# A change to a kernel

A Trainium2 kernel in Tile. Each change is traced through the code before it is run; then its result is given, and at the end why.

## The inputs

From the reference program:

~~~python
D_MODEL = 2048
BATCH = 1
SEQ = 512
DEPTH = 1
DEC_BATCH = 1
DEC_SEQ = 256
PAST_LEN = 128
MIX_WIDTH = D_MODEL
F_WIDTH = MIX_WIDTH // 2
F_GROUPS = 8
F_CH = F_WIDTH // F_GROUPS
A_WIDTH = MIX_WIDTH - F_WIDTH
HEAD_DIM = 64
N_Q_HEADS = A_WIDTH // HEAD_DIM
N_KV_HEADS = 4
GQA_GROUP = N_Q_HEADS // N_KV_HEADS
KV_WIDTH = N_KV_HEADS * HEAD_DIM
IN_WIDTH = F_WIDTH + A_WIDTH + 2 * KV_WIDTH
WINDOW = 128
BLOCK = 128
ROPE_THETA = 10000.0
D_FF = 4 * D_MODEL
EPS = 1e-6
NEG_INF = -1e30
kernel_name = "hymba_fnet_swa_encoder"
_drawn_inputs = setup_inputs
def setup_inputs(seed: int = 0) -> dict:
    key = jax.random.key(seed)
    ks = jax.random.split(key, 16)
    f32 = jnp.float32
    nrm = lambda k, shape, s: jax.random.normal(k, shape, f32) * s
    return {
        'x_prompt': nrm(ks[0], (BATCH, SEQ, D_MODEL), 1.0),
        'x_sample': nrm(ks[1], (DEC_BATCH, DEC_SEQ, D_MODEL), 1.0),
        'ln_mix_g': 1.0 + nrm(ks[2], (DEPTH, D_MODEL), 0.02),
        'w_in': nrm(ks[3], (DEPTH, D_MODEL, IN_WIDTH), D_MODEL ** -0.5),
        'w_fourier': nrm(ks[4], (DEPTH, F_GROUPS, F_CH, F_CH), F_CH ** -0.5),
        'attn_sink': nrm(ks[5], (DEPTH, N_Q_HEADS), 0.5),
        'out_norm_fourier_g': 1.0 + nrm(ks[6], (DEPTH, F_WIDTH), 0.02),
        'out_norm_attn_g': 1.0 + nrm(ks[7], (DEPTH, A_WIDTH), 0.02),
        'w_out': nrm(ks[8], (DEPTH, MIX_WIDTH, D_MODEL), MIX_WIDTH ** -0.5),
        'ln_mlp_g': 1.0 + nrm(ks[9], (DEPTH, D_MODEL), 0.02),
        'w_up': nrm(ks[10], (DEPTH, D_MODEL, D_FF), D_MODEL ** -0.5),
        'w_down': nrm(ks[11], (DEPTH, D_FF, D_MODEL), D_FF ** -0.5),
        'ln_final_g': 1.0 + nrm(ks[12], (D_MODEL,), 0.02),
    }
def setup_inputs(seed=0):
    import zlib
    import numpy as np
    out = dict(_drawn_inputs(seed))
    spreads = {}
    factors = {'attn_sink': 8.0,
     'out_norm_fourier_g': 5.141,
     'out_norm_attn_g': 5.351,
     'ln_mlp_g': 3.671,
     'ln_final_g': 2.914}
    for name, (base, spread) in spreads.items():
        noise = np.random.default_rng([zlib.crc32(name.encode()), seed]).standard_normal(out[name].shape)
        drawn = base * np.exp(spread * noise) if base else spread * noise
        out[name] = __import__('jax').numpy.asarray(drawn.astype(out[name].dtype))
    for name, factor in factors.items():
        out[name] = (out[name] * factor).astype(out[name].dtype)
    return out
~~~

## The kernel

This version passes the check below. Parts that the changes do not touch are left out, as marked.

~~~python
import heapq
import math
from contextlib import ExitStack
import numpy as np
import concourse.bass as bass
import concourse.tile as tile
from concourse import mybir
from concourse._compat import with_exitstack
F32 = mybir.dt.float32
F32R = mybir.dt.float32r
BF16 = mybir.dt.bfloat16
AF = mybir.ActivationFunctionType
ALU = mybir.AluOpType
AX = mybir.AxisListType
PSUM = bass.MemoryType.PSUM
DRAM = bass.MemoryType.DRAM
P = 128
D = 2048
SEQ = 512
DSEQ = 256
T = SEQ + DSEQ
NM = T // P
NK = D // P
DFF = 8192
NFF = DFF // P
FG = 8
NH = 16
NKV = 4
HD = 64
IN_W = 2560
EPS = 1e-6
HALF = T // 2
NEG = -1e30
@with_exitstack
def hybrid_encoder(ctx: ExitStack, tc: tile.TileContext, a: dict):
    nc = tc.nc
    ctx.enter_context(tc.manual_schedule(engines={mybir.EngineType.PE}))
    def f32(ap):
        return ap.bitcast(F32)
    cpool = ctx.enter_context(tc.tile_pool(name="cpool", bufs=1))
    wpool = ctx.enter_context(tc.tile_pool(name="wpool", bufs=1))
    dpool = ctx.enter_context(tc.tile_pool(name="dpool", bufs=1, space=DRAM))
    ident = cpool.tile([P, P], F32, tag="ident", name="ident")
    ones = cpool.tile([P, P], F32, tag="ones", name="ones")
    nc.vector.memset(ones[:], 1.0)
    mhalf = cpool.tile([P, 8], F32, tag="mhalf", name="mhalf")
    nc.vector.memset(mhalf[:], -0.5)
    def stat(name, w=NM):
        return cpool.tile([P, w], F32, tag=name, name=name)
    def split(hi, lo, src, scale=None):
        if scale is None:
            nc.scalar.activation(hi, src, AF.Copy)
            nc.vector.tensor_tensor(out=lo, in0=src, in1=f32(hi), op=ALU.subtract)
        else:
            nc.scalar.activation(hi, src, AF.Copy, scale=scale)
            nc.vector.scalar_tensor_tensor(
                out=lo, in0=src, scalar=scale, in1=f32(hi), op0=ALU.mult, op1=ALU.subtract
            )
    def wload(src, na, nb, pool=wpool, bufs=2):
        raw = pool.tile([P, na, nb], F32, tag="raw", name="raw", bufs=bufs)
        nc.sync.dma_start(raw[:], src)
        return raw
    def wsplit(raw, g=None):
        hi = wpool.tile(raw.shape, F32R, tag="wh", name="wh", bufs=4)
        lo = wpool.tile(raw.shape, F32R, tag="wl", name="wl", bufs=4)
        if g is None:
            split(hi[:], lo[:], raw[:])
        else:
            for i in range(raw.shape[1]):
                split(hi[:, i, :], lo[:, i, :], raw[:, i, :], g(i))
        return hi, lo
    def wpiece(src, na, nb, g=None):
        return wsplit(wload(src, na, nb), g)
    def rsqrt_of(out, ss, n, w, engine=nc.vector):
# ... lines 75 to 78 left out
    def x_rows(m):
        return a["x_prompt"][m * P : (m + 1) * P, :] if m < 4 else a["x_sample"][(m - 4) * P : (m - 3) * P, :]
# ... lines 81 to 83 left out
    w_out = a["w_out"].rearrange("(k p) c -> p k c", p=P)
    w_up = a["w_up"].rearrange("(k p) c -> p k c", p=P)
    w_down = a["w_down"].rearrange("(k p) c -> p k c", p=P)
    zf_d = [dpool.tile([P, T], F32, tag=f"zf{i}", name=f"zf{i}") for i in range(FG)]
# ... lines 88 to 95 stand in the diff
    g0 = cpool.tile([P, NK], F32, tag="g0", name="g0")
    gm = cpool.tile([P, NK], F32, tag="gm", name="gm")
    gcat = cpool.tile([P, NK], F32, tag="gcat", name="gcat")
    ss0, r0, r1, r2, rm, ry = (stat(x) for x in ("ss0", "r0", "r1", "r2", "rm", "ry"))
    ssx, ssy = stat("ssx", NM * 4), stat("ssy", NM * 4)
    def transpose4(ps, src):
        for i in range(4):
            nc.tensor.transpose(ps[:, i * P : (i + 1) * P], src[:, i * P : (i + 1) * P], ident[:])
    def scale_rows(tmp_pool, ps, g, bufs=None):
        tmp = tmp_pool.tile([P, 4, P], F32, tag="tmp", name="tmp", bufs=bufs)
        gb = g.rearrange("p (k o) -> p k o", o=1).to_broadcast([P, 4, P])
        nc.vector.tensor_tensor(out=tmp[:], in0=ps[:].rearrange("p (k t) -> p k t", k=4), in1=gb, op=ALU.mult)
        return tmp
    def transpose_scale_split(ps, tmp_pool, src, g, hi, lo, bufs=None):
        transpose4(ps, src)
        split(hi, lo, scale_rows(tmp_pool, ps, g, bufs)[:])
# ... lines 112 to 117 stand in the diff
        zp = ph.enter_context(tc.tile_pool(name="zp", bufs=2, reuse_waits="tile"))
        pp = ph.enter_context(tc.tile_pool(name="pp1", bufs=6, space=PSUM))
        hh, hl = [], []
        for j in range(4):
            hh.append(hp.tile([P, 4, T], F32R, tag=f"hh{j}", name=f"hh{j}"))
            hl.append(hp.tile([P, 4, T], F32R, tag=f"hl{j}", name=f"hl{j}"))
        rb = hp.tile([P, T], F32, tag="rb", name="rb")
        with tc.tile_pool(name="xp", bufs=2, reuse_waits="tile") as xp:
# ... lines 126 to 139 left out
            def v_proj(m, cut=NK):
                pv = pp.tile([P, 512], F32, tag="ps", name="pv")
# ... lines 142 to 165 left out
                pts = [pp.tile([P, 512], F32, tag="ps", name="pt") for _ in range(4)]
# ... lines 167 to 206 left out
        fp = fctx.enter_context(tc.tile_pool(name="fp", bufs=1, reuse_waits="tile"))
# ... lines 208 to 272 left out
        def stage2(g):
# ... lines 274 to 276 left out
            for out, terms in ((pe[:, 0:256], ((0, 0), (2, 2))), (pe[:, 256:512], ((1, 1), (3, 3))), (pz[:, 0:256], ((4, 0), (5, 2)))):
                for t, (s, w) in enumerate(terms):
                    for n, (l, r) in enumerate(((ah, tabh), (ah, tabl), (al, tabh))):
                        nc.tensor.matmul(out, l[:, s, :], r[:, w, :], start=(t == 0 and n == 0), stop=(t == 1 and n == 2))
            of = fp.tile([P, T], F32, tag="of", name="of")
            nc.scalar.copy(
                of[:, 0:512].rearrange("p (s two) -> p two s", two=2), pe[:].rearrange("p (two s) -> p two s", two=2)
            )
            nc.vector.tensor_scalar(out=of[:, 512:768], in0=pz[:, 0:256], scalar1=math.sqrt(2.0), scalar2=None, op0=ALU.mult)
            if g == 0:
                nc.gpsimd.tensor_tensor(out=ssf[:], in0=of[:], in1=of[:], op=ALU.mult)
            else:
# ... lines 289 to 296 stand in the diff
                nc.tensor.matmul(ps_r[:, m : m + 1], ssf[:, m * P : (m + 1) * P], ones[:, 0:1], start=True, stop=True)
            rsqrt_of(r1[:], ps_r[:, :NM], FG * P, NM)
            fctx.close()
        kt = {}
        def open_attention():
            kp = kt["kp"] = kctx.enter_context(tc.tile_pool(name="kp", bufs=1, side="right", reuse_waits="tile"))
            for name, shape, src in (
                ("mask", [P, 384], a["c_mask"]), ("cosr", [P, T], a["c_cos"]), ("sinr", [P, T], a["c_sin"]),
                ("sink", [P, NH], a["attn_sink"].partition_broadcast(P)),
            ):
                kt[name] = kp.tile(shape, F32, tag=name, name=name)
                nc.sync.dma_start(kt[name][:], src)
            kt["kdh"] = kp.tile([P, NKV, T], F32R, tag="kdh", name="kdh")
            kt["kdl"] = kp.tile([P, NKV, T], F32R, tag="kdl", name="kdl")
        def rotate(x, y, t0):
            shape = x.shape
            cb, sb = (
                kt[c][: shape[0], t0].rearrange("p (o t) -> p o t", o=1).to_broadcast(shape) for c in ("cosr", "sinr")
            )
            nc.gpsimd.tensor_tensor(out=y, in0=y, in1=sb, op=ALU.mult)
            nc.vector.tensor_tensor(out=x, in0=x, in1=cb, op=ALU.mult)
            nc.vector.tensor_tensor(out=x, in0=x, in1=y, op=ALU.add)
        def rows2(src, s):
            t0 = slice(s * HALF, (s + 1) * HALF)
            x, y = (kt["kp"].tile([P, 1, 512], F32, tag=c, name=c, bufs=n)[:, :, :HALF] for c, n in (("rx", 2), ("ry", 2)))
# ... lines 322 to 328 left out
        def keys(i, s):
            x, t0 = rows2(zk_d[i], s)
            kdh, kdl = kt["kdh"], kt["kdl"]
            for r in range(2):
                g, rs = 2 * i + r, slice(r * HD, (r + 1) * HD)
                for h in (slice(0, 64), slice(64, 128)):
                    nc.scalar.activation(kdh[h, g, t0], x[rs], AF.Copy)
                for h in (slice(0, 64), slice(64, 128)):
                    nc.vector.tensor_tensor(out=kdl[h, g, t0], in0=x[rs], in1=f32(kdh[rs, g, t0]), op=ALU.subtract)
        def queries(g, i, s):
# ... lines 339 to 378 stand in the diff
            todo.setdefault(piece, []).append(fn)
        for g in range(FG):
            p0 = 5.5 + 2 * g
            after(p0 - 1, lambda g=g: load_group(g))
            after(p0, lambda g=g: fold(g))
            for b in range(3):
                after(p0 + 1 + b // 2 * 0.5, lambda g=g, b=b: stage1(g, b))
            after(p0 + 2, lambda g=g: stage2(g))
        after(22.5, fourier_norm)
        after(23, open_attention)
        jobs = [lambda i=i, s=s: keys(i, s) for i in range(2) for s in range(2)]
        jobs += [lambda g=g, i=i, s=s: queries(g, i, s) for g in range(NKV - 1) for i in range(2) for s in range(2)]
# ... lines 391 to 397 stand in the diff
        for pair, c0 in enumerate([0, 256, 512, 768, 2048, 1024, 1280, 1536, 1792]):
            ps = [[pp.tile([P, 512], F32, tag="ps", name="pz") for _ in range(2)] for _ in range(2)]
            for j in range(4):
                wh, wl = wpiece(w_in[:, 4 * j : 4 * j + 4, c0 : c0 + 256], 4, 256)
                for c in range(2):
                    cs = slice(c * P, (c + 1) * P)
                    for i in range(4):
                        first, last = j == 0 and i == 0, j == 3 and i == 3
                        for w, h, n in ((wh, hh, 0), (wh, hl, 1), (wl, hh, 2)):
# ... lines 407 to 414 left out
                if j == 3:
                    for c in range(2):
                        zs = zp.tile([P, T], F32, tag="zs", name="zs")
                        for s in range(2):
                            hs = slice(s * HALF, (s + 1) * HALF)
                            nc.vector.tensor_tensor(out=zs[:, hs], in0=ps[c][s][:, :HALF], in1=rb[:, hs], op=ALU.mult)
                        nc.scalar.dma_start(dst[2 * pair + c], zs[:])
                for fn in todo.pop(piece, ()):
                    fn()
                piece += 1
        assert not todo
    out_ctx = ExitStack()
    op = out_ctx.enter_context(tc.tile_pool(name="op", bufs=1, reuse_waits="tile"))
    ofs = [[op.tile([P, FG, P], F32R, tag=f"of{c}{m}", name=f"of{c}{m}") for c in "hl"] for m in range(NM)]
    att = ExitStack()
# ... lines 430 to 633 stand in the diff
    tctx = ExitStack()
    tp = tctx.enter_context(tc.tile_pool(name="tp", bufs=1, side="right", reuse_waits="tile"))
    xf = tp.tile([P, 7, 2, 4, HALF], F32R, tag="xf", name="xf")
    xq_d = dpool.tile([P, 4, 4, HALF], F32, tag="xq", name="xq")
    x2_d = [dpool.tile([P, 2, 4, HALF], F32, tag=f"x2_{i}", name=f"x2_{i}") for i in range(7)]
    bctx = ExitStack()
    bp = bctx.enter_context(tc.tile_pool(name="bp", bufs=1, side="right", reuse_waits="tile"))
    def x1_transpose(pt, n, mp, yp):
        for s in range(2):
            transpose4(pt[:, s, :], yp[:, s, :])
    def x1_factors(pt, n, mp):
# ... lines 645 to 650 left out
        k0, ts = 2 * (n % 2), slice(mp * P, (mp + 1) * P)
        if n >= 2:
            nc.scalar.dma_start(xq_d[:, :, k0 : k0 + 2, ts], cx[:, 0:4])
            return
        sub = lambda out, x, y: nc.vector.tensor_tensor(out=out, in0=x, in1=y, op=ALU.subtract)
        sub(cx[:, 4:6], cx[:, 2:4], cx[:, 0:3:2])
        sub(cx[:, 6], cx[:, 3], cx[:, 4])
        sub(cx[:, 7], cx[:, 1], cx[:, 6])
        for f, c, w in ((0, 0, 2), (2, 3, 5)):
# ... lines 660 to 666 stand in the diff
                for j in range(4):
                    out_split(16 + 4 * n + j)
            pieces = out_w[1, n]
            for mp in range(3):
                outs = []
                half += 1
# ... lines 673 to 683 stand in the diff
                    if k == 3 and pending:
                        pt = pp.tile([P, 2, 512], F32, tag="pt", name="ptx", bufs=1)
                        x1_transpose(pt, *pending[0])
                        x1_factors(pt, *pending.pop(0)[:2])
                proj_slot(outs, pieces, step)
                for s, (ps, _, _) in enumerate(outs):
                    m = mp + 3 * s
                    yc = yp[:, s, :]
# ... lines 692 to 701 left out
    NG = DFF // 512
# ... lines 703 to 706 left out
    units = [(kh, g) for kh in range(2) for g in range(NG)]
    pp = ctx.enter_context(tc.tile_pool(name="pp5", bufs=4, space=PSUM, reuse_waits="tile"))
# ... lines 709 to 715 left out
        pool, tag, bufs = (wpool, "raw", 2) if c == 0 else (up, "ur", 4)
        raw = pool.tile([P, 4, 256], F32, tag=tag, name="ur", bufs=bufs)
# ... lines 718 to 736 left out
        raw = uw[u, steps[s][0]]
        wh = wpool.tile([P, 4, 256], F32R, tag="wh", name="wh", bufs=4)
# ... lines 739 to 741 left out
        raw, wh = ux[u, s]
        wl = wpool.tile([P, 4, 256], F32R, tag="wl", name="wl", bufs=4)
# ... lines 744 to 747 left out
        _, f, bank = steps[s]
        if s == first_of[bank]:
            ups[u, bank] = pp.tile([P, 2, 512], F32, tag="ps", name="pu")
        ps = ups[u, bank]
        wh, wl = ux.pop((u, s))
# ... lines 753 to 762 left out
    def up_tile(u, q, load=False):
# ... lines 764 to 768 left out
        src = ups[u, bank][:, :, :HALF]
# ... lines 770 to 811 left out
        at = lambda d: divmod(q + d, 7)
# ... lines 813 to 834 left out
    def x2_sums(i):
        ta, tb = (up.tile([P, 2, HALF], F32, tag="o", name="xt", bufs=10) for _ in range(2))
        qa, qb = xq.pop((i, 0)), xq.pop((i, 1))
        sub = lambda out, x, y: nc.vector.tensor_tensor(out=out, in0=x, in1=y, op=ALU.subtract)
# ... lines 839 to 844 left out
        fs, src = xq[i].pop(0)
        hi, lo = (up.tile([P, 2, HALF], F32R, tag="sm", name="xhl", bufs=3) for _ in range(2))
# ... lines 847 to 866 left out
    for n, mp, yp in pending:
        pts.append((pp.tile([P, 2, 512], F32, tag="ps", name="ptx"), n, mp))
# ... lines 869 to 871 left out
    up = up_ctx.enter_context(tc.tile_pool(name="up", bufs=1, reuse_waits="tile"))
# ... lines 873 to 896 left out
            raw = wpool.tile([P, 1024], F32, tag="raw", name="rw", bufs=2)
# ... lines 898 to 901 left out
        r0 = (4 * (k // 2) + 2 * q + k % 2) * P
# ... lines 903 to 930 left out
    def put(m, q, scaled, queue=nc.sync):
        y = acc4(m, q)
        if scaled:
            nc.scalar.activation(y, y, AF.Copy, scale=ry[:, m : m + 1])
        else:
            nc.vector.scalar_tensor_tensor(
                out=y, in0=y, scalar=ry[:, m : m + 1], in1=ep["gf"][:, q * 512 : (q + 1) * 512], op0=ALU.mult, op1=ALU.mult
            )
        queue.dma_start(out_rows(m)[:, q * 512 : (q + 1) * 512], y)
# ... lines 940 to 957 left out
        ss = [factor_tile(u, what) for what, _ in zip(("sr", "s2"), srcs)]
        for x, src in zip(ss, srcs):
# ... lines 960 to 965 left out
        add = lambda x, y, op: nc.vector.tensor_tensor(out=x[:], in0=x[:], in1=y[:], op=op)
# ... lines 967 to 970 left out
            wh = wpool.tile([P, 1024], F32R, tag="wh", name="wh", bufs=4)
            wl = wpool.tile([P, 1024], F32R, tag="wl", name="wl", bufs=4)
# ... lines 973 to 978 left out
    def lows(u, qs=range(2)):
        (sh, sl, sr), whl = parts[u]
        for wh, wl, t in [whl[q] for q in qs]:
# ... lines 982 to 985 left out
    def products(u, ps, m, cols=range(2)):
        _, i, j = dunits[u]
        (sh, sl, _), whl = parts[u]
# ... lines 989 to 1001 left out
    order = (4, 2, 6, 0, 1, 3, 5)
    left_terms = {1: (a21_d, s_d[3])}
    HP = NFF // 4
# ... lines 1005 to 1008 left out
    for u in range(len(units)):
# ... lines 1010 to 1013 left out
        for s in range(2 if u == 0 else 0, 7):
# ... lines 1015 to 1020 left out
            if u == 13 and s == 0:
                xs = up_ctx.enter_context(tc.tile_pool(name="xs", bufs=1, side="right", reuse_waits="tile")).tile([P, 2, 4, HALF], F32R, tag="xs", name="xs")
# ... lines 1023 to 1034 left out
    ps = [pp.tile([P, 2, 512], F32, tag="ps", name="pd") for _ in range(3)]
    ps = [x[:].rearrange("p a b -> p (a b)") for x in ps]
# ... lines 1037 to 1064 left out
            ps = [pp.tile([P, 2, 512], F32, tag="ps", name="pd") for _ in range(3)]
            ps = [x[:].rearrange("p a b -> p (a b)") for x in ps]
        final = kh == 1 and i == order[-1]
        last = j == HP // 2 - 1
# ... lines 1069 to 1173 left out
~~~

## The check

Each version is built for the chip and then run in the instruction-level simulator with its race detector on. The run must end, and the outputs must be finite and agree with the reference within bounds. A version can fail by a data race, a semaphore race, a deadlock, NaN or inf, wrong values, a read of memory that it has not written, or a refusal by the build. The simulator fills memory that was never written with NaN and refuses most reads of bytes that still belong to an earlier tile. Tile gives a tile its slot at its first write; tiles of one tag take their slots in the order in which the code first writes them, while other ready work may be reordered; a deadlock over slots is found when the kernel is built. The race detector takes semaphore waits and drains, with what follows from them, as order. Queue order serves between TensorE's matmuls and transposes, except in the row-tile case below; on another engine it does not order a compute instruction's write after an earlier compute instruction's read, whatever the distance. It also counts as data races, when nothing orders them, two engines on one PSUM bank and 32-partition quadrant, reads included; two matmuls from different row tiles of one tiling mode into one bank and quadrant; and two Pool instructions in which different Q7 cores both read or both write the same 16 partitions, the cores being counted from each operand's start partition. A wait on an engine's compute instruction covers its earlier compute instructions. Most reads of SBUF or PSUM bytes last written under another tensor's name are refused, padding included.

## Change 1, to the kernel above

~~~diff
--- before.py
+++ after.py
@@ -88,8 +88,8 @@
     zk_d = [dpool.tile([P, T], F32, tag=f"zk{i}", name=f"zk{i}") for i in range(2)]
     zq_d = [dpool.tile([2 * P, T], F32, tag=f"zq{i}", name=f"zq{i}") for i in range(NKV)]
     qr_d = [[dpool.tile([2 * P, T], F32, tag=f"q{c}{i}", name=f"q{c}{i}") for c in "hl"] for i in range(NKV - 1)]
-    of_d = dpool.tile([FG * P, T], F32, tag="of", name="ofd")
-    oa_d = [dpool.tile([NH * HD, P], F32, tag=f"oa{i}", name=f"oad{i}") for i in range(NM)]
+    of_d = [dpool.tile([P, NM, FG, P], F32, tag=f"of{c}", name=f"ofd{c}") for c in "hl"]
+    oa_d = [[dpool.tile([NH * HD, P], F32, tag=f"oa{c}{i}", name=f"oad{c}{i}") for c in "hl"] for i in range(NM)]
     y1_d = [[dpool.tile([P, 512], F32, tag=f"y1_{m}_{n}", name=f"y1_{m}_{n}") for n in range(4)] for m in range(NM)]
     x1_d = [[dpool.tile([P, 512], F32, tag=f"x1_{m}_{n}", name=f"x1_{m}_{n}") for n in range(4)] for m in range(NM)]
     s_d = [[dpool.tile([P, 2, HALF], F32, tag=f"s{i}_{j}", name=f"sd{i}_{j}") for j in range(NFF // 4)] for i in range(7)]
@@ -112,6 +112,41 @@
     vctx = ExitStack()
     vp = vctx.enter_context(tc.tile_pool(name="vp", bufs=1, side="right", reuse_waits="tile"))
     vhl = vp.tile([P, NM, NKV, 2, HD], F32R, tag="vhl", name="vhl")
+    out_w = {o: [] for o in ((half, n) for half in range(2) for n in range(4))}
+    out_seq = [(half, n, j) for half, n in out_w for j in range(4)]
+    raws = {}
+    def out_load(i):
+        half, n, j = out_seq[i]
+        k0 = half * 8 + 2 * j
+        raws[i] = wload(w_out[:, k0 : k0 + 2, n * 512 : (n + 1) * 512], 2, 512)
+    def out_high(i):
+        half, n, j = out_seq[i]
+        raw = raws[i]
+        wh = wpool.tile([P, 2, 512], F32R, tag="wh", name="wh", bufs=4)
+        if half:
+            for r in range(2):
+                nc.scalar.activation(wh[:, r], raw[:, r], AF.Copy, scale=gcat[:, 8 + 2 * j + r : 9 + 2 * j + r])
+        else:
+            nc.scalar.activation(wh[:], raw[:], AF.Copy)
+        out_w[half, n].append((wh, None))
+    def out_low(i):
+        half, n, j = out_seq[i]
+        raw, wh = raws.pop(i), out_w[half, n][j][0]
+        wl = wpool.tile([P, 2, 512], F32R, tag="wl", name="wl", bufs=4)
+        if half:
+            for r in range(2):
+                nc.vector.scalar_tensor_tensor(
+                    out=wl[:, r], in0=raw[:, r], scalar=gcat[:, 8 + 2 * j + r : 9 + 2 * j + r], in1=f32(wh[:, r]),
+                    op0=ALU.mult, op1=ALU.subtract,
+                )
+        else:
+            nc.vector.tensor_tensor(out=wl[:], in0=raw[:], in1=f32(wh[:]), op=ALU.subtract)
+        out_w[half, n][j] = (wh, wl)
+    def out_split(i):
+        out_high(i)
+        out_low(i)
+        if 20 <= i + 2 < len(out_seq) and i >= 20:
+            out_load(i + 2)
     kctx = ExitStack()
     with ExitStack() as ph:
         hp = ph.enter_context(tc.tile_pool(name="hp", bufs=1, reuse_waits="tile"))
@@ -289,8 +324,11 @@
                 sq = fp.tile([P, T], F32, tag="zf", name="sq", bufs=2)
                 nc.gpsimd.tensor_tensor(out=sq[:], in0=of[:], in1=of[:], op=ALU.mult)
                 nc.gpsimd.tensor_tensor(out=ssf[:], in0=ssf[:], in1=sq[:], op=ALU.add)
-            nc.scalar.activation(of[:], of[:], AF.Copy, scale=gcat[:, g : g + 1])
-            nc.scalar.dma_start(of_d[g * P : (g + 1) * P, :], of[:])
+            ofh = fp.tile([P, T], F32R, tag="ofh", name="ofh")
+            ofl = fp.tile([P, T], F32R, tag="ofl", name="ofl")
+            split(ofh[:], ofl[:], of[:], gcat[:, g : g + 1])
+            for c, x in enumerate((ofh, ofl)):
+                nc.scalar.dma_start(of_d[c][:, :, g, :], f32(x[:]).rearrange("p (m t) -> p m t", m=NM))
         def fourier_norm():
             ps_r = pp.tile([P, 512], F32, tag="f", name="ps_r", bufs=2)
             for m in range(NM):
@@ -339,40 +377,47 @@
             rs = slice(i * P, (i + 1) * P)
             x, t0 = rows2(zq_d[g][rs], s)
             hi = kt["kp"].tile([P, HALF], F32R, tag="rh", name="rh")
-            lo = kt["kp"].tile([P, HALF], F32, tag="rl", name="rl")
+            lo = kt["kp"].tile([P, HALF], F32R, tag="rl", name="rl")
             split(hi[:], lo[:], x, HD ** -0.5)
             nc.scalar.dma_start(qr_d[g][0][rs, t0], f32(hi[:]))
-            nc.scalar.dma_start(qr_d[g][1][rs, t0], lo[:])
+            nc.scalar.dma_start(qr_d[g][1][rs, t0], f32(lo[:]))
         units = [(b, g) for b in range(NM) for g in range(NKV)]
         state = {}
         def load_q(u):
             b, g = units[u]
             t0 = slice(b * P, (b + 1) * P)
             rows = lambda src: src[:, t0].rearrange("(h d) t -> d h t", d=HD)
-            x = kt["kp"].tile([P, 4, P], F32, tag="rx", name="rx", bufs=2)
-            state[u] = {"x": x}
+            st = state[u] = {}
             if g < NKV - 1:
-                nc.sync.dma_start(x[0:64], rows(qr_d[g][0]))
-                nc.sync.dma_start(x[64:128], rows(qr_d[g][1]))
+                st["qs"] = kt["kp"].tile([P, 4, P], F32R, tag="qs", name="qs", bufs=3)
+                nc.sync.dma_start(f32(st["qs"][0:64]), rows(qr_d[g][0]))
+                nc.sync.dma_start(f32(st["qs"][64:128]), rows(qr_d[g][1]))
                 return
-            y = kt["kp"].tile([P, 4, P], F32, tag="ry", name="ry", bufs=2)
-            nc.sync.dma_start(x[0:64], rows(zq_d[g]))
+            st["qs"] = kt["kp"].tile([P, 4, P], F32R, tag="qs", name="qs", bufs=3)
+            x = st["x"] = kt["kp"].tile([P, 4, P], F32, tag="rx", name="rx", bufs=2)[0:64]
+            y = st["y"] = kt["kp"].tile([P, 4, P], F32, tag="ry", name="ry", bufs=2)[0:64]
+            nc.sync.dma_start(x, rows(zq_d[g]))
             nc.sync.dma_start(y[0:32], rows(zq_d[g])[32:64])
             nc.sync.dma_start(y[32:64], rows(zq_d[g])[0:32])
-            state[u]["y"] = y
-        def rotate_q(u):
-            b, g = units[u]
-            if g == NKV - 1:
-                rotate(state[u]["x"][:HD], state[u].pop("y")[:HD], slice(b * P, (b + 1) * P))
-        def split_q(u):
-            x = state[u].pop("x")
-            qs = state[u]["qs"] = kt["kp"].tile([P, 4, P], F32R, tag="qs", name="qs", bufs=2)
-            if units[u][1] < NKV - 1:
-                nc.scalar.activation(qs[:], x[:], AF.Copy)
+        def table(u, c):
+            b = units[u][0]
+            return kt[c][:HD, b * P : (b + 1) * P].rearrange("p (o t) -> p o t", o=1).to_broadcast([HD, 4, P])
+        def rotate_q(u, step):
+            x, y = state[u]["x"], state[u]["y"]
+            if step == 0:
+                nc.gpsimd.tensor_tensor(out=y, in0=y, in1=table(u, "sinr"), op=ALU.mult)
+            elif step == 1:
+                nc.vector.tensor_tensor(out=x, in0=x, in1=table(u, "cosr"), op=ALU.mult)
+            else:
+                nc.vector.tensor_tensor(out=x, in0=x, in1=y, op=ALU.add)
+        def split_q(u, step):
+            x = state[u]["x"]
+            if step == 0:
+                nc.scalar.activation(state[u]["qs"][0:64], x, AF.Copy, scale=HD ** -0.5)
                 return
-            nc.scalar.activation(qs[0:64], x[0:64], AF.Copy, scale=HD ** -0.5)
+            qs = state[u]["qs"]
             nc.vector.scalar_tensor_tensor(
-                out=qs[64:128], in0=x[0:64], scalar=HD ** -0.5, in1=f32(qs[0:64]), op0=ALU.mult, op1=ALU.subtract
+                out=qs[64:128], in0=x, scalar=HD ** -0.5, in1=f32(qs[0:64]), op0=ALU.mult, op1=ALU.subtract
             )
         todo = {}
         def after(piece, fn):
@@ -391,7 +436,7 @@
         for i, fn in enumerate(jobs):
             after(23 + i // 2 if i < 4 else 25 + (i - 4) * 10 // 12 if i < 12 else 32 + (i - 12), fn)
         for u in range(2):
-            after(32.5 + u, lambda u=u: (load_q(u), split_q(u)))
+            after(32.5 + u, lambda u=u: load_q(u))
         piece = 0
         dst = [zf_d[i][:] for i in range(8)] + [zk_d[i][:] for i in range(2)]
         dst += [zq_d[i // 2][(i % 2) * P : (i % 2 + 1) * P, :] for i in range(8)]
@@ -430,204 +475,280 @@
     ap_ = att.enter_context(tc.tile_pool(name="att", bufs=2, reuse_waits="tile"))
     pp3 = att.enter_context(tc.tile_pool(name="pp3", bufs=1, space=PSUM, reuse_waits="tile"))
     mask, sink, kdh, kdl = (kt[c] for c in ("mask", "sink", "kdh", "kdl"))
-    def key_blocks(b):
+    def span(u):
+        b = units[u][0]
         lo, hi = (0, 3) if b < 4 else (4, 5)
-        return max(lo, b - 1), min(hi, b + 1)
-    def qk(u, heads):
+        k0, k1 = max(lo, b - 1), min(hi, b + 1)
+        return k0, k1 - k0 + 1
+    def scores(u, heads):
         b, g = units[u]
-        k0, k1 = key_blocks(b)
-        nk = (k1 - k0 + 1) * P
-        st = state[u]
-        for h in heads:
-            s = pp3.tile([P, 512], F32, tag="s", name="s", bufs=4)
-            st[f"s{h}"] = s
+        k0, nb = span(u)
+        st, nk = state[u], nb * P
+        s = pp3.tile([P, 512], F32, tag="s", name="s", bufs=3)
+        for i, h in enumerate(heads):
+            st["s", h] = s[:, i * 256 : i * 256 + nk]
             for n, kd in enumerate((kdl, kdh)):
-                nc.tensor.matmul(s[:, :nk], st["qs"][:, h, :], kd[:, g, k0 * P : k0 * P + nk], start=(n == 0), stop=(n == 1))
-    def row_max(u, heads):
+                nc.tensor.matmul(
+                    st["s", h], st["qs"][:, h, :], kd[:, g, k0 * P : k0 * P + nk], start=(n == 0), stop=(n == 1)
+                )
+    def row_max(u, h):
         b, g = units[u]
-        k0, k1 = key_blocks(b)
-        nk = (k1 - k0 + 1) * P
-        off = (k0 - b + 1) * P
-        st = state[u]
-        if "mx" not in st:
+        k0, nb = span(u)
+        off, st = (k0 - b + 1) * P, state[u]
+        if h == 0:
             st["mx"] = ap_.tile([P, 4], F32, tag="mx", name="mx")
-        mx = st["mx"]
-        for h in heads:
-            s = st[f"s{h}"]
-            nc.vector.tensor_tensor_reduce(
-                out=s[:, :nk], in0=s[:, :nk], in1=mask[:, off : off + nk], scale=1.0,
-                scalar=sink[:, 4 * g + h : 4 * g + h + 1], op0=ALU.add, op1=ALU.max, accum_out=mx[:, h : h + 1],
-            )
-    def exps(u):
-        b, g = units[u]
-        k0, k1 = key_blocks(b)
-        nk = (k1 - k0 + 1) * P
-        st = state[u]
-        nm = ap_.tile([P, 4], F32, tag="nm", name="nm")
-        rs = st["rs"] = ap_.tile([P, 4], F32, tag="rs", name="rs")
-        es = st["es"] = ap_.tile([P, 4], F32, tag="es", name="es")
-        p = st["p"] = ap_.tile([P, 4, 384], F32, tag="p", name="p")
-        nc.vector.tensor_scalar(out=nm[:], in0=st["mx"][:], scalar1=-1.0, scalar2=None, op0=ALU.mult)
-        nc.vector.tensor_tensor(out=es[:], in0=sink[:, 4 * g : 4 * g + 4], in1=st["mx"][:], op=ALU.subtract)
-        for h in range(4):
-            nc.scalar.activation(
-                p[:, h, :nk], st[f"s{h}"][:, :nk], AF.Exp, bias=nm[:, h : h + 1], accum_out=rs[:, h : h + 1]
-            )
-        nc.scalar.activation(es[:], es[:], AF.Exp)
-    def normalize(u):
-        k0, k1 = key_blocks(units[u][0])
-        nk = (k1 - k0 + 1) * P
-        st = state[u]
-        rs, es, p = st["rs"], st["es"], st["p"]
-        nc.vector.tensor_tensor(out=rs[:], in0=rs[:], in1=es[:], op=ALU.add)
+        s = st["s", h]
+        nc.vector.tensor_tensor_reduce(
+            out=s, in0=s, in1=mask[:, off : off + nb * P], scale=1.0,
+            scalar=sink[:, 4 * g + h : 4 * g + h + 1], op0=ALU.add, op1=ALU.max, accum_out=st["mx"][:, h : h + 1],
+        )
+    def maxima(u, step):
+        g, st = units[u][1], state[u]
+        if step < 2:
+            if step == 0:
+                st["nm"] = ap_.tile([P, 4], F32, tag="nm", name="nm")
+            hs = slice(2 * step, 2 * step + 2)
+            nc.vector.tensor_scalar(out=st["nm"][:, hs], in0=st["mx"][:, hs], scalar1=-1.0, scalar2=None, op0=ALU.mult)
+        else:
+            st["es"] = ap_.tile([P, 4], F32, tag="es", name="es")
+            nc.vector.tensor_tensor(out=st["es"][:], in0=sink[:, 4 * g : 4 * g + 4], in1=st["mx"][:], op=ALU.subtract)
+    def exps(u, h):
+        st, nk = state[u], span(u)[1] * P
+        if h == 4:
+            nc.scalar.activation(st["es"][:], st["es"][:], AF.Exp)
+            return
+        if h == 0:
+            st["rs"] = ap_.tile([P, 4], F32, tag="rs", name="rs")
+            st["p"] = ap_.tile([P, 4, 384], F32, tag="p", name="p")
+        nc.scalar.activation(
+            st["p"][:, h, :nk], st.pop(("s", h)), AF.Exp, bias=st["nm"][:, h : h + 1], accum_out=st["rs"][:, h : h + 1]
+        )
+    def row_sum(u):
+        rs = state[u]["rs"]
+        nc.vector.tensor_tensor(out=rs[:], in0=rs[:], in1=state[u]["es"][:], op=ALU.add)
         nc.vector.reciprocal(out=rs[:], in_=rs[:])
-        for h in range(4):
-            nc.gpsimd.tensor_scalar(
-                out=p[:, h, :nk], in0=p[:, h, :nk], scalar1=rs[:, h : h + 1], scalar2=1.0, op0=ALU.mult, op1=ALU.mult
-            )
-        st["pt"] = {}
+    def normalize(u, h):
+        p, nk = state[u]["p"], span(u)[1] * P
+        nc.gpsimd.tensor_scalar(
+            out=p[:, h, :nk], in0=p[:, h, :nk], scalar1=state[u]["rs"][:, h : h + 1], scalar2=1.0, op0=ALU.mult, op1=ALU.mult
+        )
     def trans(u, kb):
         st = state[u]
-        k0, k1 = key_blocks(units[u][0])
-        if k0 + kb > k1:
-            return
-        pt = pp3.tile([P, 512], F32, tag="t", name="t", bufs=2)
+        pt = st["t", kb] = pp3.tile([P, 512], F32, tag="t", name="t", bufs=2)
         for h in range(4):
             nc.tensor.transpose(pt[:, h * P : (h + 1) * P], st["p"][:, h, kb * P : (kb + 1) * P], ident[:])
-        th = ap_.tile([P, 512], F32R, tag="th", name="th", bufs=4)
-        tl = ap_.tile([P, 512], F32R, tag="tl", name="tl", bufs=4)
-        nc.scalar.activation(th[:], pt[:], AF.Copy)
-        later(lag, lambda: nc.vector.tensor_tensor(out=tl[:], in0=pt[:], in1=f32(th[:]), op=ALU.subtract))
-        st["pt"][kb] = (th, tl)
+    def trans_split(u, kb, step):
+        st = state[u]
+        if step == 0:
+            st["th", kb] = ap_.tile([P, 512], F32R, tag="th", name="th", bufs=4)
+            nc.scalar.activation(st["th", kb][:], st["t", kb][:], AF.Copy)
+        else:
+            tl = st["tl", kb] = ap_.tile([P, 512], F32R, tag="tl", name="tl", bufs=4)
+            nc.vector.tensor_tensor(out=tl[:], in0=st.pop(("t", kb))[:], in1=f32(st["th", kb][:]), op=ALU.subtract)
     def pv(u, kb):
+        g, st = units[u][1], state[u]
+        k0, nb = span(u)
+        if kb == 0:
+            st["o"] = pp3.tile([P, 512], F32, tag="o", name="o", bufs=1)
+        for n, t in enumerate((st.pop(("th", kb)), st.pop(("tl", kb)))):
+            nc.tensor.matmul(
+                st["o"][:], vhl[:, k0 + kb, g, :, :].rearrange("p a d -> p (a d)"), t[:],
+                start=(kb == 0 and n == 0), stop=(kb == nb - 1 and n == 1),
+            )
+    def take(u):
+        ob = state[u]["ob"] = ap_.tile([P, 4, P], F32, tag="ob", name="ob", bufs=2)
+        nc.scalar.copy(ob[:].rearrange("p h t -> p (h t)"), state[u].pop("o")[:])
+    def put(u):
         b, g = units[u]
-        k0, k1 = key_blocks(b)
-        if k0 + kb > k1:
-            return
-        st = state[u]
-        if kb == 0:
-            st["o"] = pp3.tile([P, 512], F32, tag="t", name="o", bufs=2)
-        o = st["o"]
-        th, tl = st["pt"].pop(kb)
-        last = k0 + kb == k1
-        for n, t in enumerate((th, tl)):
-            nc.tensor.matmul(
-                o[:], vhl[:, k0 + kb, g, :, :].rearrange("p a d -> p (a d)"), t[:],
-                start=(kb == 0 and n == 0), stop=(last and n == 1),
+        ob = state.pop(u)["ob"]
+        for c in range(2):
+            nc.sync.dma_start(
+                oa_d[b][c][g * 256 : (g + 1) * 256, :].rearrange("(h d) t -> d h t", d=HD), ob[c * HD : (c + 1) * HD]
             )
-        if last:
-            ob = ap_.tile([HD, 4 * P], F32, tag="ob", name="ob", bufs=1)
-            os = ap_.tile([HD, 4 * P], F32, tag="os", name="os", bufs=1)
-            nc.scalar.copy(ob[:], o[HD:, :])
-            def finish():
-                nc.vector.tensor_tensor(out=os[:], in0=o[:HD, :], in1=ob[:], op=ALU.add)
-                later(lag, put)
-            def put():
-                nc.scalar.dma_start(
-                    oa_d[b][g * 256 : (g + 1) * 256, :].rearrange("(h d) t -> d h t", d=HD),
-                    os[:].rearrange("p (h t) -> p h t", h=4),
-                )
-            later(lag, finish)
-            del state[u]
-    oa = {}
+    oa, oar = {}, {}
     def oa_tiles(m):
         oa[m] = [
             op.tile([P, 8, P], F32R, tag=f"of{c}{m - 1}", name=f"oa{c}{m}") for c in "hl"
         ] + [op.tile([P, P], F32, tag=f"sr{m}", name="sr")]
-    def load_oa(m, when=lambda dt, fn: fn()):
-        oa_tiles(m)
-        oh, ol, sr = oa[m]
-        raws = [op.tile([P, 4, P], F32, tag="oar", name="oar", bufs=2) for _ in range(2)]
-        for i, raw in enumerate(raws):
-            nc.sync.dma_start(raw[:], oa_d[m][i * 512 : (i + 1) * 512, :].rearrange("(k p) t -> p k t", p=P))
-        def parts_of(i):
-            split(oh[:, 4 * i : 4 * i + 4, :], ol[:, 4 * i : 4 * i + 4, :], raws[i][:])
-        def squares():
-            for raw in raws:
-                nc.gpsimd.tensor_tensor(out=raw[:], in0=raw[:], in1=raw[:], op=ALU.mult)
-            nc.gpsimd.tensor_tensor(out=raws[1][:], in0=raws[1][:], in1=raws[0][:], op=ALU.add)
-        def reduce():
-            nc.vector.tensor_reduce(out=sr[:], in_=raws[1][:].rearrange("p k t -> p t k"), op=ALU.add, axis=AX.X)
-        when(2.5, lambda: parts_of(0))
-        when(3.5, lambda: parts_of(1))
-        when(4, squares)
-        when(7.9, reduce)
-    pace, lag, t_trans, d_trans, t_pv, t_norm, t_split, t_w, xlag = 7.52, 0.55, 8.38, 1.52, 14.7, 2.66, 5.51, 43.02, 0.44
-    events, clock = [], [0.0, 0]
-    def at(t, fn):
-        clock[1] += 1
-        heapq.heappush(events, (t, clock[1], fn))
-    def later(dt, fn):
-        at(clock[0] + dt, fn)
-    def run_events(t):
-        while events and events[0][0] <= t:
-            clock[0], _, fn = heapq.heappop(events)
-            fn()
-    for u in range(len(units)):
-        t = pace * u
-        at(t - 1, lambda u=u: (qk(u, (0, 1)), row_max(u, (0, 1))))
-        at(t, lambda u=u: (qk(u, (2, 3)), row_max(u, (2, 3)), exps(u)))
-        at(t + t_norm, lambda u=u: normalize(u))
-        if u + 2 < len(units):
-            at(t + 1, lambda u=u: load_q(u + 2))
-            at(t + 3.5, lambda u=u: rotate_q(u + 2))
-            at(t + t_split, lambda u=u: split_q(u + 2))
-        for kb in range(3):
-            at(t + t_trans + d_trans * kb, lambda u=u, kb=kb: trans(u, kb))
-            at(t + t_pv, lambda u=u, kb=kb: pv(u, kb))
-    at(pace * 3 + 24, lambda: load_oa(0, later))
-    for m in range(1, NM - 1):
-        at(8 * (18 + m) + 1, lambda m=m: load_oa(m, later))
+    def oa_load(m, c):
+        for i in range(2):
+            src = oa_d[m][c][i * 512 : (i + 1) * 512, :].rearrange("(k p) t -> p k t", p=P)
+            if c == 0:
+                oar[m, i] = op.tile([P, 4, P], F32, tag="oar", name="oar", bufs=3)
+                nc.sync.dma_start(oar[m, i][:], src)
+            else:
+                nc.gpsimd.dma_start(oar[m, i][:], src, accum_op=ALU.add)
+    def oa_part(m, i, step):
+        if i == 0 and step == 0:
+            oa_tiles(m)
+        h, l = (x[:, 4 * i : 4 * i + 4, :] for x in oa[m][:2])
+        if step == 0:
+            nc.scalar.activation(h, oar[m, i][:], AF.Copy)
+        else:
+            nc.vector.tensor_tensor(out=l, in0=oar[m, i][:], in1=f32(h), op=ALU.subtract)
+    def oa_square(m, step):
+        x, y = oar[m, 0], oar[m, 1]
+        if step < 2:
+            z = (x, y)[step]
+            nc.gpsimd.tensor_tensor(out=z[:], in0=z[:], in1=z[:], op=ALU.mult)
+        else:
+            nc.gpsimd.tensor_tensor(out=y[:], in0=y[:], in1=x[:], op=ALU.add)
+    def oa_reduce(m):
+        y = oar[m, 1]
+        nc.vector.tensor_reduce(out=oa[m][2][:], in_=y[:].rearrange("p k t -> p t k"), op=ALU.add, axis=AX.X)
+    def load_oa(m):
+        oa_load(m, 0)
+        oa_load(m, 1)
+        for i in range(2):
+            for step in range(2):
+                oa_part(m, i, step)
+        for step in range(3):
+            oa_square(m, step)
+        oa_reduce(m)
     def load_of(m):
-        ofr = ap_.tile([P, FG, P], F32, tag="ofr", name="ofr")
-        nc.sync.dma_start(ofr[:], of_d[:, m * P : (m + 1) * P].rearrange("(k p) t -> p k t", p=P))
-        split(ofs[m][0][:], ofs[m][1][:], ofr[:])
+        for c in range(2):
+            nc.sync.dma_start(f32(ofs[m][c][:]), of_d[c][:, m])
     def proj_slot(outs, pieces, step=lambda k: None):
         for k in range(8):
-            wh, wl = pieces[k // 2]
-            for ps, lh, ll in outs:
-                for n, (l, w) in enumerate(((lh, wh), (lh, wl), (ll, wh))):
-                    nc.tensor.matmul(ps[:], l(k), w[:, k % 2, :], start=(k == 0 and n == 0), stop=(k == 7 and n == 2))
+            proj_step(outs, pieces, k)
             step(k)
-    out_w = {o: [] for o in ((half, n) for half in range(2) for n in range(4))}
-    out_seq = [(half, n, j) for half, n in out_w for j in range(4)]
-    raws = {}
-    def out_load(i):
+    def proj_step(outs, pieces, k):
+        wh, wl = pieces[k // 2]
+        for ps, lh, ll in outs:
+            for n, (l, w) in enumerate(((lh, wh), (lh, wl), (ll, wh))):
+                nc.tensor.matmul(ps[:], l(k), w[:, k % 2, :], start=(k == 0 and n == 0), stop=(k == 7 and n == 2))
+    slots = {}
+    def slot_step(n, m, k):
+        if k == 0:
+            slots[n, m] = pp3.tile([P, 512], F32, tag="mm", name="pm", bufs=2)
+        proj_step(
+            [(slots[n, m], lambda k: ofs[m][0][:, k, :], lambda k: ofs[m][1][:, k, :])], out_w[0, n], k
+        )
+    def slot_take(n, m):
+        xc = slots["xc", n, m] = ap_.tile([P, 512], F32, tag="xc", name="xc", bufs=2)
+        nc.scalar.activation(xc[:], slots.pop((n, m))[:], AF.Copy, scale=r1[:, m : m + 1])
+    def slot_put(n, m):
+        nc.sync.dma_start(y1_d[m][n][:], slots.pop(("xc", n, m))[:])
+    jobs = {}
+    def job(key, engine, cost, due, fn, *after, start=-1e9, wait=0.1):
+        jobs[key] = (engine, cost, due, fn, after, start, wait)
+    def in_turn(hop, slack):
+        starts, ends, free, order = {}, {}, {}, []
+        number = {key: i for i, key in enumerate(jobs)}
+        needs = {}
+        for key, j in jobs.items():
+            needs[key] = [(a[1], True) if a[0] == "<" else (a, False) for a in j[4] if a is not None]
+            needs[key] = [(a, o) for a, o in needs[key] if a in jobs]
+        users = {key: [] for key in jobs}
+        for key in jobs:
+            for a, _ in needs[key]:
+                users[a].append(key)
+        blocked = {key: len(needs[key]) for key in jobs}
+        ready = {key: jobs[key][5] for key in jobs if not blocked[key]}
+        while ready:
+            key = min(ready, key=lambda x: (max(ready[x], free.get(jobs[x][0], -1e9)), jobs[x][2], number[x]))
+            engine, cost, _, _, _, _, wait = jobs[key]
+            t = starts[key] = max(ready.pop(key), free.get(engine, -1e9))
+            free[engine], ends[key] = t + cost, t + cost + wait
+            order.append((t, len(order), key))
+            for x in users[key]:
+                blocked[x] -= 1
+                if not blocked[x]:
+                    late = hop + (slack if jobs[x][0] == PE and x[0] != "mm" else 0)
+                    ready[x] = max([jobs[x][5]] + [starts[a] if o else ends[a] + late for a, o in needs[x]])
+        assert len(order) == len(jobs)
+        return [key for _, _, key in sorted(order)]
+    PE, ACT, DVE, POOL, SP = "PE", "ACT", "DVE", "POOL", "SP"
+    PACE, SLOT = 8.8, 9.75
+    for m in range(NM):
+        job(("of", m), SP, 0.1, SLOT * m - 20, lambda m=m: load_of(m), start=-20 + m if m < 3 else 1, wait=5)
+    for i in range(22):
         half, n, j = out_seq[i]
-        k0 = half * 8 + 2 * j
-        raws[i] = wload(w_out[:, k0 : k0 + 2, n * 512 : (n + 1) * 512], 2, 512)
-    def out_split(i):
-        half, n, j = out_seq[i]
-        k0 = half * 8 + 2 * j
-        out_w[half, n].append(wsplit(raws.pop(i), (lambda r: gcat[:, k0 + r : k0 + r + 1]) if half else None))
-        if i + 2 < len(out_seq):
-            out_load(i + 2)
-    out_load(0)
-    out_load(1)
-    with tc.manual_schedule(engines={mybir.EngineType.SP}):
-        load_of(0)
-        load_of(1)
-        for i in range(4):
-            out_split(i)
-        for m in range(2, NM):
-            load_of(m)
+        need = 6 * SLOT * (n + 4 * half) + 1.4 * j
+        last = ("mm", out_seq[i - 4][1], NM - 1, 2 * out_seq[i - 4][2] + 1) if i >= 4 else None
+        job(("load", i), SP, 0.1, need - 14, lambda i=i: out_load(i), ("hi", i - 2), ("lo", i - 2), start=-22, wait=4.5)
+        if i < 20:
+            job(("hi", i), ACT, 1.2 if half else 0.96, need - 5, lambda i=i: out_high(i), ("load", i), last, ("<", ("hi", i - 1)), start=8.3 * i - 24)
+            job(("lo", i), DVE, 1.3 if half else 1.14, need - 4, lambda i=i: out_low(i), ("hi", i), last, ("<", ("lo", i - 1)))
     for n in range(4):
-        for j in range(4):
-            at(48 * n + t_w + 2 * j, lambda i=4 * n + 4 + j: out_split(i))
-    with tc.manual_schedule(engines={mybir.EngineType.SP}):
-        run_events(-1)
-        for n in range(4):
-            for m in range(NM):
-                ps = pp3.tile([P, 512], F32, tag="mm", name="pm", bufs=2)
-                slot = n * NM + m
-                proj_slot(
-                    [(ps, lambda k: ofs[m][0][:, k, :], lambda k: ofs[m][1][:, k, :])],
-                    out_w[0, n], lambda k: run_events(8 * slot + k),
+        for m in range(NM):
+            at = n * NM + m
+            before = (lambda d: divmod(at - d, NM) if at >= d else (-1, 0))
+            for k in range(8):
+                job(
+                    ("mm", n, m, k), PE, 0.69, 1e6, lambda n=n, m=m, k=k: slot_step(n, m, k),
+                    *((("mm", n, m, k - 1),) if k else (("xc", *before(2)), ("mm", *before(1), 7), ("of", m))),
+                    ("lo", 4 * n + k // 2), start=0, wait=0.2,
                 )
-                xc = ap_.tile([P, 512], F32, tag="xc", name="xc", bufs=2)
-                nc.scalar.activation(xc[:], ps[:], AF.Copy, scale=r1[:, m : m + 1])
-                later(xlag, lambda m=m, n=n, xc=xc: nc.scalar.dma_start(y1_d[m][n][:], xc[:]))
-        run_events(1e9)
+            job(("xc", n, m), ACT, 0.6, SLOT * at + 14, lambda n=n, m=m: slot_take(n, m), ("mm", n, m, 7), ("yp", *before(2)))
+            job(("yp", n, m), SP, 0.1, SLOT * at + 16, lambda n=n, m=m: slot_put(n, m), ("xc", n, m), wait=2.5)
+    banks, turns = [], []
+    for u in range(len(units)):
+        b, g = units[u]
+        nb, t0 = span(u)[1], PACE * u
+        wide = nb == 3
+        heads = [(h,) for h in range(4)] if wide else [(0, 1), (2, 3)]
+        if u >= 2:
+            job(("q", u), SP, 0.2, t0 - 8, lambda u=u: load_q(u), ("s", u - 3, 3), ("<", ("q", u - 1)), start=8 if g == 3 else -1e9, wait=3.2)
+        if g == 3:
+            job(("r0", u), POOL, 1.2, t0 - 6, lambda u=u: rotate_q(u, 0), ("q", u))
+            job(("r1", u), DVE, 0.62, t0 - 6, lambda u=u: rotate_q(u, 1), ("q", u))
+            job(("r2", u), DVE, 0.62, t0 - 5, lambda u=u: rotate_q(u, 2), ("r0", u), ("r1", u))
+            job(("q0", u), ACT, 0.56, t0 - 4, lambda u=u: split_q(u, 0), ("r2", u))
+            job(("q1", u), DVE, 0.75, t0 - 3, lambda u=u: split_q(u, 1), ("q0", u))
+        for hs in heads:
+            free = [("e", *banks[-3][:1], h) for h in banks[-3][1]] if len(banks) > 2 else []
+            follows = ("<", ("s", banks[-1][0], banks[-1][1][-1])) if banks else None
+            banks.append((u, hs))
+            job(
+                ("s", u, hs[-1]), PE, 0.36 if wide else 0.48, t0, lambda u=u, hs=hs: scores(u, hs),
+                ("q", u), ("q1", u), *free, follows, start=t0, wait=0.2,
+            )
+            for h in hs:
+                job(("m", u, h), DVE, 0.66 if wide else 0.53, t0 + 1, lambda u=u, h=h: row_max(u, h), ("s", u, hs[-1]))
+        for step in range(3):
+            job(
+                ("x", u, step), DVE, 0.1, t0 + 1 + step, lambda u=u, step=step: maxima(u, step),
+                *(("m", u, h) for h in ((0, 1), (2, 3), range(4))[step]),
+            )
+        for h in range(5):
+            job(
+                ("e", u, h), ACT, 0.13 if h == 4 else 0.56 if wide else 0.45, t0 + 3, lambda u=u, h=h: exps(u, h),
+                ("x", u, h // 2), ("t", u - 2, 1), ("t", u - 2, 2), wait=0.2,
+            )
+        job(("rs", u), DVE, 0.28, t0 + 5, lambda u=u: row_sum(u), *(("e", u, h) for h in range(5)))
+        for h in range(4):
+            job(("n", u, h), POOL, 0.6 if wide else 0.48, t0 + 5, lambda u=u, h=h: normalize(u, h), ("rs", u))
+        for kb in range(nb):
+            one = turns[-1] if turns else (-1, 0)
+            two = turns[-2] if len(turns) > 1 else (-1, 0)
+            four = turns[-4] if len(turns) > 3 else (-1, 0)
+            turns.append((u, kb))
+            job(
+                ("t", u, kb), PE, 0.44, t0 + 8, lambda u=u, kb=kb: trans(u, kb),
+                *(("n", u, h) for h in range(4)), ("h", *two), ("l", *two), ("<", ("t", *one)), wait=0.2,
+            )
+            job(("h", u, kb), ACT, 0.51, t0 + 8, lambda u=u, kb=kb: trans_split(u, kb, 0), ("t", u, kb), ("pv", *four), ("<", ("h", *one)))
+            job(("l", u, kb), DVE, 0.6, t0 + 8.5, lambda u=u, kb=kb: trans_split(u, kb, 1), ("h", u, kb), ("pv", *four), ("<", ("l", *one)))
+            job(
+                ("pv", u, kb), PE, 0.46, t0 + 9, lambda u=u, kb=kb: pv(u, kb),
+                ("l", u, kb), ("pv", u, kb - 1), ("o", u - 1), wait=0.2,
+            )
+        job(("o", u), ACT, 0.5, t0 + 11, lambda u=u: take(u), ("pv", u, nb - 1), ("put", u - 2))
+        job(("put", u), SP, 0.2, t0 + 12, lambda u=u: put(u), ("o", u), wait=2.8)
+    for m in range(NM):
+        due = SLOT * (18 + m) + 4
+        job(("a0", m), SP, 0.2, due, lambda m=m: oa_load(m, 0), *(("put", 4 * m + g) for g in range(4)), ("or", m - 2), wait=3.5)
+        job(("a1", m), POOL, 2.4, due, lambda m=m: oa_load(m, 1), ("a0", m), wait=4.5)
+        for i in range(2):
+            job(("ph", m, i), ACT, 0.62, due + 5, lambda m=m, i=i: oa_part(m, i, 0), ("a1", m), ("mm", 3, m - 1, 7), ("ph", m, i - 1))
+            job(("pl", m, i), DVE, 0.65, due + 6, lambda m=m, i=i: oa_part(m, i, 1), ("ph", m, i))
+        for i in range(3):
+            job(("sq", m, i), POOL, 1.2, due + 9, lambda m=m, i=i: oa_square(m, i), *(("pl", m, x) for x in ((i,) if i < 2 else (0, 1))), ("sq", m, i - 1))
+        job(("or", m), DVE, 1.0, due + 12, lambda m=m: oa_reduce(m), ("sq", m, 2))
+    with tc.manual_schedule(engines={getattr(mybir.EngineType, e) for e in ("Activation", "DVE", "Pool", "SP")}):
+        for key in in_turn(0.05, 0.4):
+            jobs[key][3]()
     att.close()
     kctx.close()
     vctx.close()
@@ -660,7 +781,6 @@
             hi, lo = (xf[:, f : f + w, o, k0 : k0 + 2, ts] for o in range(2))
             split(hi, lo, cx[:, c : c + w])
     with tc.tile_pool(name="pp4", bufs=1, space=PSUM, reuse_waits="tile") as pp:
-        load_oa(5)
         pending, half = [], 0
         for n in range(4):
             if n > 0:
@@ -673,11 +793,8 @@
                 yp = op.tile([P, 2, 512], F32, tag=f"of{'hl'[half % 2]}5", name="yp")
                 prs = [pp.tile([P, 512], F32, tag="pr", name="pr", bufs=2) for _ in range(2 if n == 0 else 0)]
                 for s, m in enumerate((mp, mp + 3)):
-                    nc.sync.dma_start(yp[:, s, :], y1_d[m][n][:])
-                    xr = op.tile([P, 4, P], F32, tag="oar", name="xr", bufs=2)
-                    xr_ = xr[:].rearrange("p k t -> p (k t)")
-                    nc.sync.dma_start(xr_, x_rows(m)[:, n * 512 : (n + 1) * 512])
-                    nc.gpsimd.tensor_tensor(out=yp[:, s, :], in0=yp[:, s, :], in1=xr_, op=ALU.add)
+                    nc.sync.dma_start(yp[:, s, :], x_rows(m)[:, n * 512 : (n + 1) * 512])
+                    nc.gpsimd.dma_start(yp[:, s, :], y1_d[m][n][:], accum_op=ALU.add)
                     ps = pp.tile([P, 512], F32, tag="mm", name="pm", bufs=4)
                     outs.append((ps, lambda k, m=m: oa[m][0][:, k, :], lambda k, m=m: oa[m][1][:, k, :]))
                 def step(k):
~~~

### Trace

1. The diff, in order.
 - `of_d` becomes two hi/lo DRAM tensors, and `oa_d` two per block.
 - The `out_*` helpers move up and split into load (`raw`, 2), high (`wh`, 4) and low (`wl`, 4).
 - `stage2` writes `ofh`/`ofl` to `of_d[c]`.
 - `queries`: `rl` becomes F32R. `load_q` fills `qs` (3) directly; `rotate_q` and `split_q` take steps.
 - The early calls drop `split_q`.
 - The attention phase becomes a job list ordered by `in_turn`, with tags `s` 3, `t` 2, `o` 1, `mm` 2 (PSUM), `xc` 2, `th`/`tl` 4, `ob` 2 and `oar` 3.
 - Manual order now holds for Activation, DVE, Pool and SP, with PE already manual.
 - `load_oa(5)` goes.
 - `yp` is loaded from x, then y1 is added by a Pool DMA.

2. Fourier path. `ofs[m][c]` takes `of_d[c][:, m]`, a [P, FG, P] block. `stage2` writes `of_d[c][:, :, g, :]` from [P, 768] viewed as [P, 6, 128], and g runs 0..7, so every byte is written before `load_of`. Shapes agree. The hi/lo subtraction now precedes the DRAM trip.

3. `out_*` indices. Jobs load i = 0..21 and split i = 0..19. Later, n = 1 calls `out_split(16 + 4 * n + j)`, which is 20..23. At i = 20 the guard `20 <= i + 2 < len(out_seq) and i >= 20` loads 22; at 29 it loads 31; at 30 nothing. Indices 20 and 21 were loaded by jobs. Each raw is written once before its split, so this closes.

4. PSUM. s 3 + t 2 + o 1 + mm 2 = 8 banks. Two-head scores share one bank: columns 0:256 and 256:512, with `start` per head. The second head's start clears bits of the first, whose two matmuls have already finished, and the Trainium skill's PSUM page says the bits are cleared but not the data. The row maxima follow `("s", u, hs[-1])`, after both heads. Clean.

5. `oa_d` content. `vhl` gives the high product on partitions 0:64 and the low one on 64:128. `take` copies all 128 rows to `ob`, and `put` sends `ob[c * HD : (c + 1) * HD]` to `oa_d[b][c]`. `oa_load(m, 0)` loads the first, and `oa_load(m, 1)` adds the second with `accum_op=ALU.add` on gpsimd, the engine the DMA page ties accumulate to. The values match the old `finish` sum. The accumulate reads the tile the SP load wrote, a dependency Tile sees. This closes.

6. Slots of `oar`. `oar[m, i] = op.tile([P, 4, P], F32, tag="oar", name="oar", bufs=3)` makes two tiles per m. Job `("a0", m)` waits for the puts of units 4m..4m+3 and `("or", m - 2)`. The first writes run:
 - m = 0: two slots.
 - m = 1: the third slot, then one from m = 0, needing `oar[0, 0]` free after `("sq", 0, 2)`.
 - m = 2: one slot from `oar[0, 1]`, free after `("or", 0)`; the other must come from an m = 1 tile.
 
 Both m = 1 tiles are read by `oa_square(1, 2)`: x is `oar[1, 0]`, y is `oar[1, 1]`. So does the second DMA of `oa_load(2, 0)` wait for `("sq", 1, 2)`? With three slots it must. The wait named in the job, `("or", 0)`, does not cover it.

7. When does `("sq", 1, 2)` come? It needs `("pl", 1, 0)` and `("pl", 1, 1)`, which need `("ph", 1, i)`, which needs `("mm", 3, m - 1, 7)` = `("mm", 3, 0, 7)`. The buffers force this too: `oa_tiles(1)` reuses tags `ofh0`/`ofl0`, and `ofs[0]` is read until slot (3, 0), the nineteenth of 24.

8. Where does `in_turn` place `("a0", 2)`? It picks the smallest start time; `due` only breaks ties. Unit 11 starts at 8.8 * 11 = 96.8 and its put comes roughly 12 later, so a0(2) is placed near 112. `("or", 0)` is far earlier: put 3 near 40, then a0 3.5, a1 about 7, the parts and squares about 8, so near 60. `ph` for m = 0 names `("mm", 3, -1, 7)`, not in `jobs`, and is filtered.

 `("mm", 3, 0, 7)` needs 19 * 8 steps of 0.69, which is 105 of PE, plus about 4 per attention unit for the units ahead of it. Attention wins every tie, since `mm` has due 1e6. That puts it near 150 or later. Nothing moves a0(2) behind it.

9. Is the stall on SP harmless? SP order is fixed by `manual_schedule`, and the DMA page says a semaphore wait sits on the issuing sequencer. Everything after that DMA on SP is held: later `put`, `q` and `yp`.

 Around 112 about 11 or 12 mm slots have been placed. The next `slot_take` tiles use `xc`, bufs=2, freed only by `slot_put`, a `yp` DMA on SP. With `yp` held, ACT stops at the third `xc`. The `mm` banks (2) are not drained, PE stops, and `("mm", 3, 0, 7)` is never reached. `ph(1)` never runs, `sq(1, 2)` never runs, and SP never moves. The cycle is closed.

10. Could another slot serve? The tag has three slots. At a0(2), two are held by m = 1 and one goes to `oar[2, 0]`. At a0(1) the same shape is harmless: `("sq", 0, 2)` is past by about 60 while put 7 is near 76.

11. Other places. `qs` has 3 slots: `("q", u)` follows `("s", u - 3, 3)`, a match. `ob` 2 with `("put", u - 2)` matches, as does `xc` 2 with `before(2)`. `s` 3 with `banks[-3]` matches, as do `t` 2 and `th` 4. In the last hunk `yp` is written by the x load and then accumulated on gpsimd; both touch one tile, so Tile orders them. `load_oa` is left uncalled in the printed lines.

12. Weighing. Values, banks and the other slot counts close. The `oar` ring is one short of what `("or", m - 2)` assumes, and the SP queue then waits on work that needs later SP instructions. The placement rests on the job costs, with a margin of tens of units. The forecast is a slot deadlock, found at the build, before any value is computed.

Verdict before the run: it deadlocks (chance of passing: 8 in 100).

### Result

The version deadlocked.

~~~text
DeadlockException: Deadlock detected!
Tile yp_6673 (needed by I-6676, InstDMACopy from kernel.py::796) is waiting for a slot of tag 'ofl5' of pool 'op' (bufs=1); all of that tag's slots are held by ofl5_4065.
Tile yp_6742 (needed by I-6745, InstDMACopy from kernel.py::796) is waiting for a slot of tag 'ofh5' of pool 'op' (bufs=1); all of that tag's slots are held by ofh5_4064.
Tile oar_5489 (needed by I-5490, InstDMACopy from kernel.py::578) is waiting for a slot of tag 'oar' (without tag= or offset=, a tile's tag is its name) of pool 'op' (bufs=3); all of that tag's slots are held by oar_5064, oar_5066, oar_5487.
If the tiles on a line above must be live at the same time, raise bufs= for their tag or give some of them another tag.
  line 1286, in kernel: with tile.TileContext(nc) as tc:
~~~

## Trying a fix

Steps 6 to 10 found this: `oar_5489` is the second tile of `oa_load(2, 0)`; `oar_5064` and `oar_5066` are those of m = 1, and `oar_5487` is `oar[2, 0]`. Both `yp` lines are downstream, on `ofs[5]`. The repair needs `a0` placed after the squares of m - 1, without more SBUF.

~~~diff
--- before.py
+++ after.py
@@ -739,5 +739,5 @@
     for m in range(NM):
         due = SLOT * (18 + m) + 4
-        job(("a0", m), SP, 0.2, due, lambda m=m: oa_load(m, 0), *(("put", 4 * m + g) for g in range(4)), ("or", m - 2), wait=3.5)
+        job(("a0", m), SP, 0.2, due, lambda m=m: oa_load(m, 0), *(("put", 4 * m + g) for g in range(4)), ("or", m - 1), wait=3.5)
         job(("a1", m), POOL, 2.4, due, lambda m=m: oa_load(m, 1), ("a0", m), wait=4.5)
         for i in range(2):
~~~

`("or", m - 1)` follows `("sq", m - 1, 2)`, the last use of `oar[m - 1, 0]`, so both loads of m find slots in the ring of three. `or(1)` leads back to `("mm", 3, 0, 7)`, never to `a0(2)`, so the job graph stays acyclic. No space is added. The risk is another wait outside the job list, such as the narrow units' `es` ring, or a race or value fault that the deadlock hid. Chance of passing: 80 in 100.

The patched version passed the check.

The pass confirms that ordering `("a0", m)` after `("or", m - 1)` removes the deadlock; the patched version was not run on a chip. The patch cures the fault with slightly more order than needed: `("sq", m - 1, 2)` beside `("or", m - 2)` would do. It gives up part of the early load: the first tile of `oa_load(m, 0)` needs only `("or", m - 2)` for its slot, yet now waits too.

## Why change 1 failed

The decisive rule is in the code and the message: a tag has `bufs` slots, and the manual order fixes each engine's instructions. Where a job takes a slot that is not yet free, the release must not depend on an instruction that stands behind that job in its engine's order.

Before the change, `load_oa(m, later)` for m = 1 to 4 stood at `8 * (18 + m) + 1`, after slot (3, m - 1), whose number is 18 + m - 1. The readers of `ofs[m - 1]` thus came first, and the loads of m did not wait on matmuls that lay ahead.

On a chip. The build stops while the instructions are being ordered, so no program exists and nothing reaches a chip.

The trace in hindsight. Step 6 decided it: three slots against a wait on `("or", m - 2)`. Steps 7 to 9 find that SP waits on work that needs later SP instructions, and the passing run, in which only the job that `("a0", m)` names is different, bears that out.

The message lists no waiting `xc` tile, so step 9's stop of ACT at the third `xc` is not borne out. Step 9 also leaves the `load` jobs out of what SP holds, and they give a direct link: `("mm", 3, 0, 7)` needs `("lo", 15)` and so `("load", 15)`, which follows `("hi", 13)` and so `("mm", 2, 5, 3)`. By the trace's times that load stands behind the stalled DMA on SP.

The recounts hold: 19 * 8 * 0.69 is 104.9, (3, 0) is the nineteenth of 24 slots, and unit 11 starts at 96.8.

Step 8's "about 4 per attention unit" is false for most units. Wide ones cost 1.44 + 1.32 + 1.38 = 4.14, but only blocks 1 and 2 are wide; the other 16 units cost 0.96 + 0.88 + 0.92 = 2.76. With the first 12 units that gives about 149, still well past 112.

Step 5's high and low halves of `vhl` rest on left-out lines. The placements near 112 and 150 are estimates; no run shows them.

To carry over. When a hand-ordered job list names the release that frees a rotating tile, count tiles per job against `bufs`: two tiles per step and a wait on step m - 2 need four slots. With fewer, find the real last reader and check whether it depends on instructions queued behind the waiting one. If it does not, the wait ends by itself; if it does, place the job after that reader, for example by naming it in the job, or give the tag another slot or some of the tiles another tag.
